# A change to a kernel

A Trainium2 kernel in Tile for eight cores. Each change is traced through the code before it is run; then its result is given, and at the end why.

## The inputs

From the reference program:

~~~python
D_MODEL = 1024
BATCH = 1
SEQ = 2048
DEPTH = 1
N_MIXERS = 2
N_DIFF_LAYERS = (DEPTH + N_MIXERS - 1) // N_MIXERS
N_RET_LAYERS = DEPTH // N_MIXERS
DIFF_HEADS = 8
DIFF_HEAD_DIM = D_MODEL // DIFF_HEADS // 2
DIFF_V_DIM = 2 * DIFF_HEAD_DIM
Q_BLOCK = 128
NUM_BUCKETS = 32
MAX_EXACT = NUM_BUCKETS // 2
MAX_DISTANCE = 128
RET_HEADS = 4
RET_QK_DIM = D_MODEL
RET_HEAD_DK = RET_QK_DIM // RET_HEADS
RET_V_DIM = 2 * D_MODEL
RET_HEAD_DV = RET_V_DIM // RET_HEADS
RET_CHUNK = 128
RET_IN_DIM = 2 * RET_QK_DIM + 2 * RET_V_DIM
N_GROUPS = 4
EXPERTS_PER_GROUP = 8
N_EXPERTS = N_GROUPS * EXPERTS_PER_GROUP
TOP_K_INNER = 2
EXPERT_FF = D_MODEL // 2
ROW_BLOCK = 128
RMS_EPS = 1e-6
SUBLN_EPS = 1e-5
kernel_name = "hybrid_diffattn_retnet_hmoe"
_drawn_inputs = setup_float32
def setup_float32(seed: int = 0) -> dict:
    key = jax.random.key(0)
    ks = jax.random.split(key, 20)
    def nrm(k, shape, scale):
        return jax.random.normal(k, shape, jnp.float32) * scale
    return {
        "x": nrm(ks[0], (BATCH, SEQ, D_MODEL), 1.0),
        "rel_bias_table": nrm(ks[1], (NUM_BUCKETS, DIFF_HEADS), 0.2),
        "norm_mix": 1.0 + nrm(ks[2], (DEPTH, D_MODEL), 0.01),
        "norm_ffn": 1.0 + nrm(ks[3], (DEPTH, D_MODEL), 0.01),
        "norm_final": 1.0 + nrm(ks[4], (D_MODEL,), 0.01),
        "diff_w_in": nrm(ks[5], (N_DIFF_LAYERS, D_MODEL, 3 * D_MODEL), D_MODEL ** -0.5),
        "diff_lambda_qk": nrm(ks[6], (N_DIFF_LAYERS, 4, DIFF_HEAD_DIM), 0.1),
        "diff_subln": 1.0 + nrm(ks[7], (N_DIFF_LAYERS, DIFF_V_DIM), 0.01),
        "diff_w_out": nrm(ks[8], (N_DIFF_LAYERS, D_MODEL, D_MODEL), D_MODEL ** -0.5),
        "ret_w_in": nrm(ks[9], (N_RET_LAYERS, D_MODEL, RET_IN_DIM), D_MODEL ** -0.5),
        "ret_w_out": nrm(ks[10], (N_RET_LAYERS, RET_V_DIM, D_MODEL), RET_V_DIM ** -0.5),
        "moe_w_group": nrm(ks[11], (DEPTH, D_MODEL, N_GROUPS), D_MODEL ** -0.5),
        "moe_b_group": nrm(ks[12], (DEPTH, N_GROUPS), 0.01),
        "moe_w_expert": nrm(ks[13], (DEPTH, D_MODEL, N_EXPERTS), D_MODEL ** -0.5),
        "moe_b_expert": nrm(ks[14], (DEPTH, N_EXPERTS), 0.01),
        "moe_w_gate": nrm(ks[15], (DEPTH, N_EXPERTS, D_MODEL, EXPERT_FF), D_MODEL ** -0.5),
        "moe_w_up": nrm(ks[16], (DEPTH, N_EXPERTS, D_MODEL, EXPERT_FF), D_MODEL ** -0.5),
        "moe_w_down": nrm(ks[17], (DEPTH, N_EXPERTS, EXPERT_FF, D_MODEL), EXPERT_FF ** -0.5),
    }
def setup_float32(seed=0):
    import zlib
    import numpy as np
    out = dict(_drawn_inputs(seed))
    spreads = {}
    factors = {'norm_mix': 3.012,
     'norm_ffn': 3.744,
     'norm_final': 5.755,
     'diff_subln': 3.761,
     'moe_b_group': 7.57,
     'moe_b_expert': 4.816}
    for name, (base, spread) in spreads.items():
        noise = np.random.default_rng([zlib.crc32(name.encode()), seed]).standard_normal(out[name].shape)
        drawn = base * np.exp(spread * noise) if base else spread * noise
        out[name] = jnp.asarray(drawn.astype(out[name].dtype))
    for name, factor in factors.items():
        out[name] = (out[name] * factor).astype(out[name].dtype)
    return out
def setup_inputs():
    return {k: jnp.asarray(v).astype(jnp.bfloat16) for k, v in setup_float32(0).items()}
~~~

## The kernel

This version passes the check below.

~~~python
import math
import ml_dtypes
import numpy as np
import concourse.bass as bass
from concourse import mybir
from concourse.kernels.custom_comms.mesh import (
    tile_mesh_allgather_device,
    tile_mesh_alltoall_device,
    tile_mesh_reducescatter_device,
)
BF = mybir.dt.bfloat16
F16 = mybir.dt.float16
F32 = mybir.dt.float32
I32 = mybir.dt.int32
ACT = mybir.ActivationFunctionType
OP = mybir.AluOpType
AX = mybir.AxisListType.X
GROUPS = [list(range(8))]
NEG = -1e30
CAP = 128
def input_shard_spec():
    eight = ("core_a", "core_b", "hbm")
    return {
        "moe_w_gate": (None, eight, None, None),
        "moe_w_up": (None, eight, None, None),
        "moe_w_down": (None, eight, None, None),
    }
def _rel_tables():
    n = np.arange(0, 256)
    nf = np.maximum(n, 16).astype(np.float32)
    large = 16 + (np.log(nf / np.float32(16)) / np.float32(math.log(8.0)) * 16).astype(np.int32)
    bucket = np.where(n < 16, n, np.minimum(large, 31))
    onehot = np.zeros((32, 384), np.float32)
    mask = np.zeros((128, 384), np.float32)
    for u in range(384):
        rel = 255 - u
        if rel < 0:
            mask[:, u] = -NEG
        else:
            onehot[bucket[rel], u] -= 1.0
            onehot[31, u] += 1.0
    return onehot.astype(ml_dtypes.bfloat16), mask
def kernel(tc, ins, outs):
    nc = tc.nc
    out = outs[0]
    x = ins["x"][0]
    onehot_np, mask_np = _rel_tables()
    c_onehot = nc.inline_tensor(onehot_np)
    c_mask = nc.inline_tensor(mask_np[:, :].copy())
    c_id32 = nc.inline_tensor(np.eye(128, dtype=np.float32))
    c_idb = nc.inline_tensor(np.eye(128).astype(ml_dtypes.bfloat16))
    c_idh = nc.inline_tensor(np.eye(128).astype(np.float16))
    lt = np.triu(np.ones((128, 128), np.float32), 1)
    c_lt = nc.inline_tensor(lt.astype(ml_dtypes.bfloat16))
    c_iota = nc.inline_tensor(np.tile(np.arange(CAP, dtype=np.float32), (128, 1)).astype(ml_dtypes.bfloat16))
    c_trash = nc.inline_tensor((1024 + np.arange(128, dtype=np.float32))[:, None].copy())
    tokc = np.zeros((128, 8, 4, 3), np.float32)
    tokc[:, :, :, 0] = np.arange(8)[None, :, None]
    tokc[:, :, :, 1] = np.arange(128)[:, None, None]
    tokc[:, :, :, 2] = 1.0
    c_tok = nc.inline_tensor(tokc.astype(ml_dtypes.bfloat16))
    c_thr = nc.inline_tensor(np.tile(128.0 * np.arange(1, 8, dtype=np.float32), (128, 1)))
    import contextlib
    pid = nc.sync.partition_id()
    apid = nc.scalar.partition_id()
    st = contextlib.ExitStack()
    with st:
        cp = st.enter_context(tc.sbuf_pool(name="const", bufs=1))
        dp = st.enter_context(tc.tile_pool(name="dram", bufs=1, space=bass.MemoryType.DRAM))
        po_ = st.enter_context(tc.sbuf_pool(name="post", bufs=1))
        po2 = st.enter_context(tc.sbuf_pool(name="post2", bufs=2))
        psT = st.enter_context(tc.psum_pool(name="psT", bufs=2))
        psQ = st.enter_context(tc.psum_pool(name="psQ", bufs=1))
        psV = st.enter_context(tc.psum_pool(name="psV", bufs=1))
        sa = contextlib.ExitStack()
        ap_ = sa.enter_context(tc.sbuf_pool(name="attn", bufs=1))
        a2 = sa.enter_context(tc.sbuf_pool(name="attn2", bufs=2))
        a4 = sa.enter_context(tc.sbuf_pool(name="attn4", bufs=4))
        psS = sa.enter_context(tc.psum_pool(name="psS", bufs=4))
        sq_ = contextlib.ExitStack()
        q1 = sq_.enter_context(tc.sbuf_pool(name="qkv1", bufs=1, side="right"))
        q2 = sq_.enter_context(tc.sbuf_pool(name="qkv2", bufs=2, side="right"))
        q6 = sq_.enter_context(tc.sbuf_pool(name="qkv6", bufs=6, side="right"))
        def bank(dt=F32, shape=(128, 512)):
            return psQ.tile(list(shape), dt, name="q")
        xt = []
        def load_x(n):
            t = q6.tile([128, 1024], BF, name="xt")
            nc.sync.dma_start(t[:], x[n * 128:(n + 1) * 128, :])
            xt.append(t)
        def const(src, shape, dt, name, pool=None):
            t = (pool or cp).tile(shape, dt, name=name)
            nc.gpsimd.dma_start(t[:], src)
            return t
        wsl = q1.tile([128, 8, 3, 128], BF, name="wsl")
        win = ins["diff_w_in"][0].rearrange("(c p) n -> p c n", p=128)
        for j in range(3):
            nc.scalar.dma_start(wsl[:, :, j, :], win[:, :, bass.ds(apid * 128 + j * 1024, 128)])
        load_x(0)
        idb = const(c_idb[:, :], [128, 128], BF, "idb")
        gmix = const(ins["norm_mix"][0].rearrange("(c p) -> p c", p=128), [128, 8], BF, "gmix")
        for n in range(1, 4):
            load_x(n)
        id32 = const(c_id32[:, :], [128, 128], F32, "id32")
        ones32 = cp.tile([128, 128], F32, name="ones32")
        nc.gpsimd.memset(ones32[:], 1.0)
        one1 = cp.tile([128, 1], F32, name="one1")
        nc.gpsimd.memset(one1[:], 1.0)
        mhalf = cp.tile([128, 16], F32, name="mhalf")
        nc.gpsimd.memset(mhalf[:], -0.5)
        gmix32 = cp.tile([128, 8], F32, name="gmix32")
        nc.vector.tensor_copy(gmix32[:], gmix[:])
        oh = const(c_onehot[:, :], [32, 384], BF, "oh", q1)
        msk = const(c_mask[:, :], [128, 384], F32, "msk", q1)
        tcol = q1.tile([32, 1], BF, name="tcol")
        nc.sync.dma_start(tcol[:], ins["rel_bias_table"][:, bass.ds(pid, 1)])
        idh = const(c_idh[:, :], [128, 128], F16, "idh")
        lq = cp.tile([128, 4, 64], BF, name="lq")
        nc.gpsimd.dma_start(lq[:].rearrange("p a b -> p (a b)"), ins["diff_lambda_qk"][0].rearrange("a b -> (a b)").partition_broadcast(128))
        gsubb = const(ins["diff_subln"][0].partition_broadcast(128), [128, 128], BF, "gsubb")
        strip = cp.tile([128, 768], F32, name="strip")
        nc.gpsimd.memset(strip[:], 0.0)
        Hd = [dp.tile([1024, 1024], BF, name=f"Hd{p}") for p in range(2)]
        acc = [dp.tile([1152, 1024], BF, name=f"acc{p}") for p in range(2)]
        skew = dp.tile([128, 384], F32, name="skew")
        with tc.high_priority():
            Wh = q1.tile([128, 8, 384], BF, name="Wh")
            Wl = q1.tile([128, 8, 384], BF, name="Wl")
            for c in range(8):
                wv = wsl[:, c, :, :].rearrange("p a b -> p (a b)")
                nc.scalar.activation(Wh[:, c, :], wv, ACT.Identity, scale=gmix32[:, c:c + 1])
                nc.vector.scalar_tensor_tensor(Wl[:, c, :], wv, gmix32[:, c:c + 1], Wh[:, c, :], op0=OP.mult, op1=OP.subtract)
        tcolb = q1.tile([32, 128], BF, name="tcolb")
        nc.vector.tensor_copy(tcolb[:], tcol[:, 0:1].to_broadcast([32, 128]))
        pb = psV.tile([128, 512], F32, name="v")
        nc.tensor.matmul(pb[:, 0:384], tcolb[:], oh[:], start=True, stop=True)
        vals = q1.tile([128, 384], F32, name="vals")
        nc.vector.tensor_tensor(vals[:], pb[:, 0:384], msk[:], op=OP.add)
        nc.sync.dma_start(skew[:, :], vals[:])
        sk = bass.AP(skew[:, :].tensor, skew[:, :].offset + 127, [[383, 128], [1, 256]])
        nc.sync.dma_start(strip[:, 512:768], sk)
        gsub = cp.tile([128, 128], F32, name="gsub")
        nc.vector.tensor_scalar(gsub[:], gsubb[:], 0.8, None, op0=OP.mult)
        lam = cp.tile([128, 4], F32, name="lam")
        lscr = cp.tile([128, 64], F32, name="lscr")
        nc.vector.tensor_tensor_reduce(lscr[:], lq[:, 0, :], lq[:, 1, :], scale=1.0, scalar=0.0, op0=OP.mult, op1=OP.add, accum_out=lam[:, 0:1])
        nc.vector.tensor_tensor_reduce(lscr[:], lq[:, 2, :], lq[:, 3, :], scale=1.0, scalar=0.0, op0=OP.mult, op1=OP.add, accum_out=lam[:, 1:2])
        nc.scalar.activation(lam[:, 0:2], lam[:, 0:2], ACT.Exp)
        nc.vector.tensor_sub(lam[:, 2:3], lam[:, 1:2], lam[:, 0:1])
        nc.vector.tensor_scalar(lam[:, 3:4], lam[:, 2:3], -0.2, None, op0=OP.add)
        neglam = lam[:, 3:4]
        x2 = [cp.tile([128, 1024], F32, name=f"x2_{p}") for p in range(2)]
        cwm = [cp.tile([128, 8, 4], F32, name=f"cwm{p}") for p in range(2)]
        ssq = q1.tile([128, 16], F32, name="ssq")
        rstd = q1.tile([128, 16], F32, name="rstd")
        sqj = q1.tile([128, 1024], BF, name="sqj")
        kh = ap_.tile([128, 2048], F16, name="kh")
        kl = ap_.tile([128, 2048], F16, name="kl")
        V = ap_.tile([128, 16, 256], F16, name="V")
        snd = [ap_.tile([128, 8, 256], F16, name=f"snd{p}") for p in range(2)]
        Q = {}
        X = {}
        def qkv_units(c):
            u = []
            sl = slice(4 * c, 4 * c + 4)
            ks = slice(512 * c, 512 * c + 512)
            st_ = {}
            def tr(n):
                if n == 0:
                    st_["xT"] = q2.tile([128, 8, 512], BF, name="xT")
                t = xt[4 * c + n]
                tp = psT.tile([128, 8, 128], BF, name="tp")
                for d in range(8):
                    nc.tensor.transpose(tp[:, d, :], t[:, d * 128:(d + 1) * 128], idb[:])
                nc.vector.tensor_copy(st_["xT"][:, :, n * 128:(n + 1) * 128], tp[:])
                nc.scalar.activation(sqj[:], t[:], ACT.Square, accum_out=ssq[:, 4 * c + n:4 * c + n + 1])
                if n == 3:
                    ms = q2.tile([128, 4], F32, name="ms")
                    nc.gpsimd.tensor_scalar(ms[:], ssq[:, sl], 1.0 / 1024, 1e-6, op0=OP.mult, op1=OP.add)
                    nc.gpsimd.tensor_tensor(rstd[:, sl], ms[:], mhalf[:, 0:4], op=OP.pow)
                    st_["dg"] = []
                    for m in range(4):
                        dg = q2.tile([128, 128], F32, name=f"dg{m % 2}")
                        nc.gpsimd.tensor_scalar(dg[:], id32[:], rstd[:, 4 * c + m:4 * c + m + 1], None, op0=OP.mult)
                        st_["dg"].append(dg)
                    for m in range(4 * c + 4, min(16, 4 * c + 8)):
                        load_x(m)
            def rb():
                prb = psT.tile([128, 512], F32, name="tp")
                for n in range(4):
                    nc.tensor.matmul(prb[:, n * 128:(n + 1) * 128], ones32[:], st_["dg"][n][:], start=True, stop=True)
                st_["rB"] = q2.tile([128, 512], F32, name="rB")
                nc.scalar.copy(st_["rB"][:], prb[:])
            def mm(jj, part):
                if part == 0:
                    st_["ps"] = bank()
                ps = st_["ps"]
                for k in range(4 * part, 4 * part + 4):
                    d, W = k // 2, (Wh, Wl)[k % 2]
                    nc.tensor.matmul(ps[:], W[:, d, jj * 128:(jj + 1) * 128], st_["xT"][:, d, :], start=(k == 0), stop=(k == 15))
                if part == 3:
                    if jj == 0:
                        Q[c] = (a2.tile([128, 512], F16, name="qh"), a2.tile([128, 512], F16, name="ql"))
                        hi, lo, sc = Q[c][0][:], Q[c][1][:], -0.125
                    else:
                        hi, lo, sc = kh[:, ks], kl[:, ks], 1.0
                    t32 = q2.tile([128, 512], F32, name="t32")
                    nc.vector.scalar_tensor_tensor(t32[:], ps[:], sc, st_["rB"][:], op0=OP.mult, op1=OP.mult)
                    nc.scalar.copy(hi, t32[:])
                    nc.gpsimd.tensor_tensor(lo, t32[:], hi, op=OP.subtract)
            def vv(n):
                ps = bank()
                for k in range(16):
                    d, W = k // 2, (Wh, Wl)[k % 2]
                    nc.tensor.matmul(ps[:, 0:128], st_["xT"][:, d, n * 128:(n + 1) * 128], W[:, d, 256:384], start=(k == 0), stop=(k == 15))
                b = 4 * c + n
                nc.scalar.activation(V[:, b, 0:128], ps[:, 0:128], ACT.Identity, scale=rstd[:, b:b + 1])
                nc.vector.scalar_tensor_tensor(V[:, b, 128:256], ps[:, 0:128], rstd[:, b:b + 1], V[:, b, 0:128], op0=OP.mult, op1=OP.subtract)
            T = [lambda n=n: tr(n) for n in range(4)]
            K = [lambda n=n: mm(1, n) for n in range(4)]
            QQ = [lambda n=n: mm(0, n) for n in range(4)]
            VV = [lambda n=n: vv(n) for n in range(4)]
            return T + K[:3] + [rb] + K[3:] + QQ + VV
        marks = {}
        SM = {}
        def s_units(i):
            nk = (i + 1) * 128
            qs = slice((i % 4) * 128, (i % 4) * 128 + 128)
            nj = (nk + 511) // 512
            st_ = {}
            def chunk(j):
                qh, ql = Q[i // 4]
                if j == 0:
                    st_["S"] = [a2.tile([128, 2048], F32, name=f"S{m}") for m in range(2)]
                    st_["sm"] = a4.tile([128, 16], F32, name="sm")
                S, sm = st_["S"], st_["sm"]
                w = min(512, nk - 512 * j)
                kk = slice(512 * j, 512 * j + w)
                ps = [psS.tile([128, 512], F32, name="s") for m in range(2)]
                for ti, (a, b) in enumerate(((qh, kh), (ql, kh), (qh, kl))):
                    for m in range(2):
                        r = slice(64 * m, 64 * m + 64)
                        marks[i] = nc.tensor.matmul(ps[m][:, 0:w], a[r, qs], b[r, kk], start=(ti == 0), stop=(ti == 2))
                for m in range(2):
                    off = max(0, 768 - (nk - 512 * j))
                    nc.vector.tensor_tensor_reduce(
                        S[m][:, kk], ps[m][:, 0:w], strip[:, off:off + w], scale=1.0,
                        scalar=(-NEG if j == 0 else sm[:, 4 * m + j - 1:4 * m + j]), op0=OP.add, op1=OP.min,
                        accum_out=sm[:, 4 * m + j:4 * m + j + 1])
                if j == nj - 1:
                    for m in range(2):
                        nc.scalar.activation(S[m][:, 0:nk], S[m][:, 0:nk], ACT.Exp, scale=-1.0, bias=sm[:, 4 * m + nj - 1:4 * m + nj], accum_out=sm[:, 10 + m:11 + m])
                    SM[i] = (S, sm)
            return [lambda j=j: chunk(j) for j in range(nj)]
        AA = {}
        def combine(i):
            nk = (i + 1) * 128
            S, sm = SM[i]
            nc.vector.reciprocal(sm[:, 12:14], sm[:, 10:12])
            nc.vector.scalar_tensor_tensor(sm[:, 14:15], sm[:, 10:11], sm[:, 13:14], neglam, op0=OP.mult, op1=OP.mult)
            A = a2.tile([128, 2048], F16, name="A")
            nd = nk if i < 6 else ((i + 1) * 11 // 16) * 128
            nc.vector.scalar_tensor_tensor(A[:, 0:nd], S[1][:, 0:nd], sm[:, 14:15], S[0][:, 0:nd], op0=OP.mult, op1=OP.add)
            if nd < nk:
                nc.gpsimd.tensor_scalar(S[1][:, nd:nk], S[1][:, nd:nk], sm[:, 14:15], None, op0=OP.mult)
                nc.gpsimd.tensor_tensor(A[:, nd:nk], S[1][:, nd:nk], S[0][:, nd:nk], op=OP.add)
            AA[i] = (A, sm)
        OO = {}
        def pv_units(i):
            st_ = {"AT": {}}
            ng = (i + 4) // 4
            def step(g):
                A, sm = AA[i]
                if g < ng:
                    AT = a2.tile([128, 4, 128], F16, name="AT")
                    st_["AT"][g] = AT
                    tp = psT.tile([128, 4, 128], F16, name="tp")
                    nb = min(4, i + 1 - 4 * g)
                    for b in range(nb):
                        nc.tensor.transpose(tp[:, b, :], A[:, (4 * g + b) * 128:(4 * g + b + 1) * 128], idh[:])
                    nc.scalar.copy(AT[:, 0:nb, :], tp[:, 0:nb, :])
                if g > 0:
                    if g == 1:
                        st_["po"] = psV.tile([128, 128], F32, name="v")
                    h = g - 1
                    for b in range(4 * h, min(i + 1, 4 * h + 4)):
                        for hl in range(2):
                            nc.tensor.matmul(st_["po"][:], st_["AT"][h][:, b - 4 * h, :], V[:, b, hl * 128:(hl + 1) * 128], start=(b == 0 and hl == 0), stop=(b == i and hl == 1))
                if g == ng:
                    po = st_["po"]
                    o = a2.tile([128, 2, 128], F32, name="o")
                    ohl = a2.tile([128, 256], F16, name="ohl")
                    nc.scalar.activation(o[:, 0, :], po[:], ACT.Square, scale=sm[:, 12:13], accum_out=sm[:, 15:16])
                    s2 = a4.tile([128, 3], F32, name="s2")
                    nc.gpsimd.tensor_scalar(s2[:, 0:1], sm[:, 15:16], 1.0 / 128, 1e-5, op0=OP.mult, op1=OP.add)
                    nc.gpsimd.tensor_tensor(s2[:, 1:2], s2[:, 0:1], mhalf[:, 0:1], op=OP.pow)
                    nc.gpsimd.tensor_tensor(s2[:, 2:3], s2[:, 1:2], sm[:, 12:13], op=OP.mult)
                    nc.vector.scalar_tensor_tensor(o[:, 1, :], po[:], s2[:, 2:3], gsub[:], op0=OP.mult, op1=OP.mult)
                    nc.scalar.copy(ohl[:, 0:128], o[:, 1, :])
                    nc.vector.tensor_tensor(ohl[:, 128:256], o[:, 1, :], ohl[:, 0:128], op=OP.subtract)
                    OO[i] = ohl
            return [lambda g=g: step(g) for g in range(ng + 1)]
        def otr(i):
            ohl = OO[i]
            tp = psT.tile([128, 4, 128], F16, name="tp")
            for h in range(2):
                nc.tensor.transpose(tp[:, h, :], ohl[:, h * 128:(h + 1) * 128], idh[:])
            nc.scalar.copy(snd[i // 8][:, i % 8, :], tp[:, 0:2, :].rearrange("p a b -> p (a b)"))
        SYNC = mybir.DependencyInfo(mybir.DependencyClass.Sync, mybir.DependencyReason.DATA)
        def after(inst, target):
            tc.add_manual_dep(getattr(inst, "ins", inst), getattr(target, "ins", target).name, SYNC, reason="dma order")
        def late_consts(tg, tg2):
            nonlocal gffn, gfin, wr, br, woutb, xr, ltb, iota, trash, thr, R, onesb
            woutb = cp.tile([128, 8, 1024], BF, name="woutb")
            d = nc.sync.dma_start(woutb[:], ins["diff_w_out"][0].rearrange("(h v) n -> v h n", v=128))
            after(d, tg)
            xr = []
            for p in range(2):
                t = cp.tile([128, 1024], BF, name=f"xr{p}")
                d = nc.sync.dma_start(t[:], x[bass.ds(pid * 128 + p * 1024, 128), :])
                after(d, tg)
                xr.append(t)
            gffn = const(ins["norm_ffn"][0].partition_broadcast(128), [128, 1024], BF, "gffn")
            gfin = const(ins["norm_final"][:].partition_broadcast(128), [128, 1024], BF, "gfin")
            wr = cp.tile([128, 8, 36], F32, name="wr")
            nc.gpsimd.dma_start(wr[:, :, 0:4], ins["moe_w_group"][0].rearrange("(c p) e -> p c e", p=128))
            nc.gpsimd.dma_start(wr[:, :, 4:36], ins["moe_w_expert"][0].rearrange("(c p) e -> p c e", p=128))
            br = cp.tile([128, 36], BF, name="br")
            nc.gpsimd.dma_start(br[:, 0:4], ins["moe_b_group"][0].partition_broadcast(128))
            nc.gpsimd.dma_start(br[:, 4:36], ins["moe_b_expert"][0].partition_broadcast(128))
            onesb = cp.tile([128, 128], BF, name="onesb")
            nc.gpsimd.memset(onesb[:], 1.0)
            ltb = const(c_lt[:, :], [128, 128], BF, "ltb")
            iota = const(c_iota[:, :], [128, CAP], BF, "iota")
            trash = const(c_trash[:, :], [128, 1], F32, "trash")
            thr = const(c_thr[:, :], [128, 7], F32, "thr")
            R = []
            for p in range(2):
                t = cp.tile([128, 8, 4, 5], BF, name=f"R{p}")
                nc.gpsimd.dma_start(t[:, :, :, 0:3], c_tok[:, :, :, :])
                R.append(t)
            zt = po_.tile([128, 1024], BF, name="hb")
            nc.vector.memset(zt[:], 0.0)
            for p in range(2):
                d = nc.sync.dma_start(acc[p][:, :].rearrange("(g q) n -> q g n", q=128), zt[:].unsqueeze(1).to_broadcast([128, 9, 1024]))
                after(d, tg2)
        gffn = gfin = wr = br = woutb = xr = ltb = iota = trash = thr = R = onesb = None
        RCV = {}
        def post_a2a(p):
            rcv = po_.tile([128, 8, 256], F16, name="rcv")
            RCV[p] = rcv
            tile_mesh_alltoall_device(tc, rcv[:], snd[p][:], replica_groups=GROUPS)
        def post_out(p, hf, part):
            rcv = RCV[p]
            if part == 0:
                RCV["ps"] = bank()
            ps = RCV["ps"]
            if True:
                for h in range(4 * part, 4 * part + 4):
                    for l in range(2):
                        marks["o", p, hf] = nc.tensor.matmul(ps[:], rcv[:, h, l * 128:(l + 1) * 128], woutb[:, h, hf * 512:(hf + 1) * 512], start=(h == 0 and l == 0), stop=(h == 7 and l == 1))
            if part == 1:
                nc.vector.tensor_tensor(x2[p][:, hf * 512:(hf + 1) * 512], ps[:], xr[p][:, hf * 512:(hf + 1) * 512], op=OP.add)
        HN = {}
        def post_norm(p):
            r = po2.tile([128, 24], F32, name="r")
            hb = po_.tile([128, 1024], BF, name="hb")
            nc.scalar.activation(hb[:], x2[p][:], ACT.Square, accum_out=r[:, 0:1])
            nc.gpsimd.tensor_scalar(r[:, 1:2], r[:, 0:1], 1.0 / 1024, 1e-6, op0=OP.mult, op1=OP.add)
            nc.gpsimd.tensor_tensor(r[:, 2:3], r[:, 1:2], mhalf[:, 0:1], op=OP.pow)
            hn = po_.tile([128, 1024], F32, name="hn")
            nc.vector.scalar_tensor_tensor(hn[:], x2[p][:], r[:, 2:3], gffn[:], op0=OP.mult, op1=OP.mult)
            nc.scalar.copy(hb[:], hn[:])
            HN[p] = (r, hb, hn)
            hv = Hd[p][:, :].rearrange("(r q) n -> r q n", r=8)
            tile_mesh_allgather_device(tc, hv, hb[:], "R q n -> S R q n", replica_groups=GROUPS, stream="hb")
        def post_route(p):
            r, hb, hn = HN[p]
            hT = po_.tile([128, 8, 128], F32, name="hT")
            for q in range(2):
                tp = psT.tile([128, 4, 128], F32, name="tp")
                for d in range(4):
                    nc.tensor.transpose(tp[:, d, :], hn[:, (4 * q + d) * 128:(4 * q + d + 1) * 128], id32[:])
                nc.vector.tensor_copy(hT[:, 4 * q:4 * q + 4, :], tp[:])
            pl = bank()
            for d in range(8):
                nc.tensor.matmul(pl[:, 0:36], hT[:, d, :], wr[:, d, :], start=(d == 0), stop=(d == 7))
            L = po2.tile([128, 36], F32, name="L")
            nc.vector.tensor_tensor(L[:], pl[:, 0:36], br[:], op=OP.add)
            nc.vector.tensor_reduce(r[:, 3:4], L[:, 0:4], axis=AX, op=OP.max)
            nc.vector.tensor_scalar(r[:, 4:5], r[:, 3:4], -1.0, None, op0=OP.mult)
            ge = po2.tile([128, 8], F32, name="ge")
            nc.scalar.activation(ge[:, 0:4], L[:, 0:4], ACT.Exp, bias=r[:, 4:5], accum_out=r[:, 5:6])
            nc.vector.reciprocal(r[:, 6:7], r[:, 5:6])
            nc.vector.tensor_scalar(ge[:, 4:8], L[:, 0:4], r[:, 3:4], 1e30, op0=OP.is_lt, op1=OP.mult)
            sel = po2.tile([128, 4, 8], F32, name="sel")
            nc.vector.tensor_tensor(sel[:], L[:, 4:36].rearrange("p (g e) -> p g e", g=4), ge[:, 4:8].unsqueeze(2).to_broadcast([128, 4, 8]), op=OP.subtract)
            selv = sel[:].rearrange("p g e -> p (g e)")
            nc.vector.max(r[:, 8:16], selv)
            nc.vector.tensor_sub(r[:, 16:17], r[:, 9:10], r[:, 8:9])
            nc.scalar.activation(r[:, 17:18], r[:, 16:17], ACT.Exp)
            nc.vector.tensor_scalar(r[:, 18:19], r[:, 17:18], 1.0, None, op0=OP.add)
            nc.vector.reciprocal(r[:, 19:20], r[:, 18:19])
            nc.vector.tensor_tensor(r[:, 20:21], r[:, 19:20], r[:, 6:7], op=OP.mult)
            nc.vector.tensor_tensor(r[:, 21:22], r[:, 20:21], r[:, 17:18], op=OP.mult)
            cw = po2.tile([128, 32], F32, name="cw")
            cw2 = po2.tile([128, 32], F32, name="cw2")
            nc.vector.tensor_scalar(cw[:], selv, r[:, 8:9], r[:, 20:21], op0=OP.is_equal, op1=OP.mult)
            nc.vector.tensor_scalar(cw2[:], selv, r[:, 9:10], r[:, 21:22], op0=OP.is_equal, op1=OP.mult)
            cws = po2.tile([128, 8, 4], F32, name="cws")
            nc.vector.tensor_tensor(cws[:].rearrange("p a b -> p (a b)"), cw[:], cw2[:], op=OP.add)
            tile_mesh_alltoall_device(tc, cwm[p][:], cws[:], replica_groups=GROUPS)
        lists = {}
        def moe_list(p):
            CW = cwm[p]
            mk = po2.tile([128, 8, 4], BF, name="mk")
            nc.vector.tensor_scalar(mk[:], CW[:], 0.0, None, op0=OP.is_gt)
            nc.vector.tensor_copy(R[p][:, :, :, 3], CW[:])
            nc.vector.tensor_tensor(R[p][:, :, :, 4], CW[:], R[p][:, :, :, 3], op=OP.subtract)
            pa = psT.tile([128, 2, 32], F32, name="tp")
            mkv = mk[:].rearrange("p g e -> p (g e)")
            nc.tensor.matmul(pa[:, 0, :], ltb[:], mkv, start=True, stop=True)
            nc.tensor.matmul(pa[:, 1, :], onesb[:], mkv, start=True, stop=True)
            tot = po2.tile([128, 8, 4], F32, name="tot")
            nc.vector.tensor_copy(tot[:].rearrange("p g e -> p (g e)"), pa[:, 1, :])
            inc = po2.tile([128, 8, 4], F32, name="inc")
            zz = po2.tile([128, 8], F32, name="zz")
            nc.vector.memset(zz[:], 0.0)
            for e in range(4):
                nc.vector.tensor_tensor_scan(inc[:, :, e], tot[:, :, e], zz[:], 0.0, op0=OP.add, op1=OP.add)
            pos = po2.tile([128, 8, 4], F32, name="pos")
            nc.vector.tensor_tensor(pos[:], inc[:], tot[:], op=OP.subtract)
            posv = pos[:].rearrange("p g e -> p (g e)")
            nc.vector.tensor_tensor(posv, pa[:, 0, :], posv, op=OP.add)
            nc.vector.scalar_tensor_tensor(posv, posv, 1.0, mkv, op0=OP.add, op1=OP.mult)
            nc.vector.tensor_scalar(posv, posv, -1.0, None, op0=OP.add)
            ov = po2.tile([128, 12], F32, name="ov")
            nc.vector.tensor_reduce(ov[:, 0:1], inc[:, 7, :], axis=AX, op=OP.max)
            nc.vector.tensor_scalar(ov[:, 1:8], thr[:], ov[:, 0:1], None, op0=OP.is_lt)
            nc.vector.tensor_reduce(ov[:, 8:9], ov[:, 1:8], axis=AX, op=OP.add)
            ovi = po2.tile([128, 1], I32, name="ovi")
            nc.vector.tensor_copy(ovi[:], ov[:, 8:9])
            lists[p] = (pos, ovi)
        def dispatch(p, e, pos, m2, m4):
            ohs = m2.tile([128, 8, CAP], BF, name="ohs")
            nc.vector.tensor_tensor(ohs[:], iota[:].unsqueeze(1).to_broadcast([128, 8, CAP]), pos[:, :, e:e + 1].to_broadcast([128, 8, CAP]), op=OP.is_equal)
            pl = psT.tile([128, 8], F32, name="tp")
            for g in range(8):
                nc.tensor.matmul(pl[:, 0:5], ohs[:, g, :], R[p][:, g, e, :], start=(g == 0), stop=(g == 7))
            tl = m4.tile([128, 8], F32, name="tl")
            nc.vector.tensor_copy(tl[:, 0:5], pl[:, 0:5])
            ii = m4.tile([128, 4], F32, name="ii")
            gi = m4.tile([128, 2], I32, name="gi")
            nc.vector.scalar_tensor_tensor(ii[:, 0:1], tl[:, 0:1], 128.0, tl[:, 1:2], op0=OP.mult, op1=OP.add)
            nc.vector.tensor_scalar(ii[:, 1:2], tl[:, 2:3], -1.0, 1.0, op0=OP.mult, op1=OP.add)
            nc.vector.scalar_tensor_tensor(ii[:, 1:2], ii[:, 1:2], trash[:, 0:1], ii[:, 0:1], op0=OP.mult, op1=OP.add)
            nc.vector.tensor_tensor(ii[:, 2:3], tl[:, 3:4], tl[:, 4:5], op=OP.add)
            nc.vector.tensor_copy(gi[:], ii[:, 0:2])
            xe = m4.tile([128, 1024], BF, name="xe")
            nc.gpsimd.indirect_dma_start(
                out=xe[:], out_offset=None, in_=Hd[p][:, :],
                in_offset=bass.IndirectOffsetOnAxis(ap=gi[:, 0:1], axis=0))
            return xe, ii, gi
        def compute(p, e, d, m2):
            wg, wu, wd = ew[e]
            xe, ii, gi = d
            tp = psT.tile([128, 8, 128], BF, name="tp")
            for d_ in range(8):
                nc.tensor.transpose(tp[:, d_, :], xe[:, d_ * 128:(d_ + 1) * 128], idb[:])
            xeT = m2.tile([128, 8, CAP], BF, name="xeT")
            nc.vector.tensor_copy(xeT[:], tp[:])
            pg = psE.tile([128, 512], F32, name="e")
            pu = psE.tile([128, 512], F32, name="e")
            for f in range(4):
                for d_ in range(8):
                    nc.tensor.matmul(pg[:, f * 128:(f + 1) * 128], wg[:, d_, f * 128:(f + 1) * 128], xeT[:, d_, :], start=(d_ == 0), stop=(d_ == 7))
            for f in range(4):
                for d_ in range(8):
                    nc.tensor.matmul(pu[:, f * 128:(f + 1) * 128], wu[:, d_, f * 128:(f + 1) * 128], xeT[:, d_, :], start=(d_ == 0), stop=(d_ == 7))
            sg = m2.tile([128, 512], BF, name="sg")
            nc.scalar.activation(sg[:], pg[:], ACT.Silu)
            hT = m2.tile([128, 4, CAP], BF, name="hTe")
            nc.vector.tensor_tensor(hT[:].rearrange("p a b -> p (a b)"), pu[:], sg[:], op=OP.mult)
            ys = m2.tile([128, 1024], BF, name="ys")
            for hf in range(2):
                py = psE.tile([128, 512], F32, name="e")
                for f in range(4):
                    nc.tensor.matmul(py[:], hT[:, f, :], wd[:, f, hf * 512:(hf + 1) * 512], start=(f == 0), stop=(f == 3))
                nc.scalar.activation(ys[:, hf * 512:(hf + 1) * 512], py[:], ACT.Identity, scale=ii[:, 2:3])
            nc.gpsimd.indirect_dma_start(
                out=acc[p][:, :], out_offset=bass.IndirectOffsetOnAxis(ap=gi[:, 1:2], axis=0),
                in_=ys[:], in_offset=None, compute_op=OP.add)
        def overflow(p, m2, m4, mc):
            pos, ovi = lists[p]
            nb = nc.values_load(ovi[0:1, 0:1], min_val=0, max_val=7)
            posb = po2.tile([128, 8, 4], F32, name="posb")
            nc.vector.tensor_copy(posb[:], pos[:])
            with tc.If(nb > 0):
                with tc.For_i(0, nb, 1):
                    nc.vector.tensor_scalar(posb[:], posb[:], -128.0, None, op0=OP.add)
                    for e in range(4):
                        compute(p, e, dispatch(p, e, posb, m2, m4), mc)
        def final(p, m1):
            accS = cp.tile([128, 8, 1024], BF, name="woutb")
            tile_mesh_alltoall_device(tc, accS[:], acc[p][0:1024, :], "R (S q) n -> S q R n", replica_groups=GROUPS, stream="fin")
            x3 = po_.tile([128, 1024], F32, name="hn")
            r = po2.tile([128, 24], F32, name="r")
            for hf in range(2):
                ps = psE.tile([128, 512], F32, name="e")
                for s_ in range(8):
                    nc.tensor.matmul(ps[:], idb[:], accS[:, s_, hf * 512:(hf + 1) * 512], start=(s_ == 0), stop=(s_ == 7))
                nc.vector.tensor_tensor(x3[:, hf * 512:(hf + 1) * 512], ps[:], x2[p][:, hf * 512:(hf + 1) * 512], op=OP.add)
            fin = po_.tile([128, 1024], BF, name="hb")
            nc.scalar.activation(fin[:], x3[:], ACT.Square, accum_out=r[:, 0:1])
            nc.gpsimd.tensor_scalar(r[:, 1:2], r[:, 0:1], 1.0 / 1024, 1e-6, op0=OP.mult, op1=OP.add)
            nc.gpsimd.tensor_tensor(r[:, 2:3], r[:, 1:2], mhalf[:, 0:1], op=OP.pow)
            nc.vector.scalar_tensor_tensor(fin[:], x3[:], r[:, 2:3], gfin[:], op0=OP.mult, op1=OP.mult)
            every = m1.tile([128, 8, 1024], BF, name="every")
            tile_mesh_allgather_device(tc, every[:], fin[:], "R p f -> S p R f", replica_groups=GROUPS, stream="fin")
            ov = out[0].rearrange("(a r q) n -> a q r n", a=2, r=8)
            nc.sync.dma_start(ov[p], every[:])
        ew = {}
        def load_expert(pool, e, tg=None):
            g_ = pool.tile([128, 8, 512], BF, name=f"wg{e}")
            u_ = pool.tile([128, 8, 512], BF, name=f"wu{e}")
            d_ = pool.tile([128, 4, 1024], BF, name=f"wd{e}")
            ds = [nc.sync.dma_start(g_[:], ins["moe_w_gate"][0, e].rearrange("(c p) f -> p c f", p=128)),
                  nc.sync.dma_start(u_[:], ins["moe_w_up"][0, e].rearrange("(c p) f -> p c f", p=128)),
                  nc.sync.dma_start(d_[:], ins["moe_w_down"][0, e].rearrange("(c p) f -> p c f", p=128))]
            if tg is not None:
                for d in ds:
                    after(d, tg)
            ew[e] = (g_, u_, d_)
        def rr(*lists_):
            total = max(len(l) for l in lists_)
            done = [0] * len(lists_)
            for k in range(total):
                for n, l in enumerate(lists_):
                    want = ((k + 1) * len(l) + total - 1) // total
                    while done[n] < want:
                        l[done[n]]()
                        done[n] += 1
        order = [0, 1, 2, 3, 4, 5, 6, 7, 11, 10, 9, 15, 14, 13, 12, 8]
        PE_ONLY = {mybir.EngineType.PE}
        fill = {}
        for c, first in ((1, 0), (2, 4), (3, 8)):
            n = 4 if c < 3 else 3
            u = qkv_units(c)
            for k in range(n):
                fill[first + k] = u[k * len(u) // n:(k + 1) * len(u) // n]
        def out_units(p):
            return [lambda hf=hf, part=part: post_out(p, hf, part) for hf in range(2) for part in range(2)]
        dd = {}
        sr = contextlib.ExitStack()
        def late_pool():
            sq_.close()
            r1 = sr.enter_context(tc.sbuf_pool(name="ew", bufs=1, side="right", reuse_waits="tile"))
            load_expert(r1, 0)
            load_expert(r1, 1)
            return (sr.enter_context(tc.sbuf_pool(name="m2", bufs=2, side="right", reuse_waits="tile")),
                    sr.enter_context(tc.sbuf_pool(name="m4", bufs=4, side="right", reuse_waits="tile")))
        with tc.manual_schedule(engines=PE_ONLY):
            for f in qkv_units(0):
                f()
            n_t = len(order)
            for k in range(n_t + 3):
                cur = order[k] if k < n_t else None
                prev = order[k - 1] if 1 <= k <= n_t else None
                old = order[k - 2] if 2 <= k < n_t + 2 else None
                anc = order[k - 3] if 3 <= k else None
                if prev is not None:
                    combine(prev)
                units = [s_units(cur) if cur is not None else [], pv_units(old) if old is not None else [], list(fill.get(k, []))]
                if anc is not None:
                    pos_ = min(len(units[1]), 2)
                    units[1].insert(pos_, lambda anc=anc: otr(anc))
                if k == 12:
                    units[2] += out_units(0)
                if k == 14:
                    units[2] += [lambda: post_route(0)]
                if k == 17:
                    units[2] += [lambda: moe_list(0)]
                rr(*[u for u in units if u])
                if k == 4:
                    late_consts(marks[0], marks[3])
                if k == 10:
                    post_a2a(0)
                    m2, m4 = late_pool()
                if k == 12:
                    post_norm(0)
        for e in range(4):
            dd[0, e] = dispatch(0, e, lists[0][0], m2, m4)
        sa.close()
        with contextlib.ExitStack() as sm_:
            m1 = sm_.enter_context(tc.sbuf_pool(name="m1", bufs=1))
            mc = sm_.enter_context(tc.sbuf_pool(name="mc", bufs=2))
            psE = sm_.enter_context(tc.psum_pool(name="psE", bufs=4))
            post_a2a(1)
            for f in out_units(1):
                f()
            post_norm(1)
            post_route(1)
            load_expert(m1, 2, marks["o", 1, 0])
            load_expert(m1, 3, marks["o", 1, 0])
            for e in range(4):
                compute(0, e, dd[0, e], mc)
            overflow(0, m2, m4, mc)
            moe_list(1)
            for e in range(4):
                dd[1, e] = dispatch(1, e, lists[1][0], m2, m4)
            final(0, m1)
            for e in range(4):
                compute(1, e, dd[1, e], mc)
            overflow(1, m2, m4, mc)
            final(1, m1)
        sr.close()
~~~

## The check

Each version is built for the chip and then run in the instruction-level simulator with its race detector on. The run must end, and the outputs must be finite and agree with the reference within bounds. A version can fail by a data race, a semaphore race, a deadlock, NaN or inf, wrong values, a read of memory that it has not written, or a refusal by the build. The simulator fills memory that was never written with NaN and refuses most reads of bytes that still belong to an earlier tile. Tile gives a tile its slot at its first write; tiles of one tag take their slots in the order in which the code first writes them, while other ready work may be reordered; a deadlock over slots is found when the kernel is built. The race detector takes semaphore waits and drains, with what follows from them, as order. Queue order serves between TensorE's matmuls and transposes, except in the row-tile case below; on another engine it does not order a compute instruction's write after an earlier compute instruction's read, whatever the distance. It also counts as data races, when nothing orders them, two engines on one PSUM bank and 32-partition quadrant, reads included; two matmuls from different row tiles of one tiling mode into one bank and quadrant; and two Pool instructions in which different Q7 cores both read or both write the same 16 partitions, the cores being counted from each operand's start partition. A wait on an engine's compute instruction covers its earlier compute instructions. Most reads of SBUF or PSUM bytes last written under another tensor's name are refused, padding included.

## Change 1, to the kernel above

~~~diff
--- before.py
+++ after.py
@@ -80,14 +80,8 @@
         sq_ = contextlib.ExitStack()
         q1 = sq_.enter_context(tc.sbuf_pool(name="qkv1", bufs=1, side="right"))
         q2 = sq_.enter_context(tc.sbuf_pool(name="qkv2", bufs=2, side="right"))
-        q6 = sq_.enter_context(tc.sbuf_pool(name="qkv6", bufs=6, side="right"))
         def bank(dt=F32, shape=(128, 512)):
             return psQ.tile(list(shape), dt, name="q")
-        xt = []
-        def load_x(n):
-            t = q6.tile([128, 1024], BF, name="xt")
-            nc.sync.dma_start(t[:], x[n * 128:(n + 1) * 128, :])
-            xt.append(t)
         def const(src, shape, dt, name, pool=None):
             t = (pool or cp).tile(shape, dt, name=name)
             nc.gpsimd.dma_start(t[:], src)
@@ -96,11 +90,13 @@
         win = ins["diff_w_in"][0].rearrange("(c p) n -> p c n", p=128)
         for j in range(3):
             nc.scalar.dma_start(wsl[:, :, j, :], win[:, :, bass.ds(apid * 128 + j * 1024, 128)])
-        load_x(0)
+        xr = []
+        for p in range(2):
+            t = cp.tile([128, 1024], BF, name=f"xr{p}")
+            nc.sync.dma_start(t[:], x[bass.ds(pid * 128 + p * 1024, 128), :])
+            xr.append(t)
         idb = const(c_idb[:, :], [128, 128], BF, "idb")
         gmix = const(ins["norm_mix"][0].rearrange("(c p) -> p c", p=128), [128, 8], BF, "gmix")
-        for n in range(1, 4):
-            load_x(n)
         id32 = const(c_id32[:, :], [128, 128], F32, "id32")
         ones32 = cp.tile([128, 128], F32, name="ones32")
         nc.gpsimd.memset(ones32[:], 1.0)
@@ -108,6 +104,30 @@
         nc.gpsimd.memset(one1[:], 1.0)
         mhalf = cp.tile([128, 16], F32, name="mhalf")
         nc.gpsimd.memset(mhalf[:], -0.5)
+        ssq = q1.tile([128, 2], F32, name="ssq")
+        rs2 = q1.tile([128, 2], F32, name="rs2")
+        rstd = q1.tile([128, 16], F32, name="rstd")
+        sqj = q1.tile([128, 1024], BF, name="sqj")
+        xT = [q1.tile([128, 8, 1024], BF, name=f"xT{p}") for p in range(2)]
+        xs = [q1.tile([128, 8, 128], BF, name=f"xs{p}") for p in range(2)]
+        row = q1.tile([1, 256], F32, name="row")
+        rows = q1.tile([1, 8, 256], F32, name="rows")
+        with tc.high_priority():
+            for p in range(2):
+                nc.scalar.activation(sqj[:], xr[p][:], ACT.Square, accum_out=ssq[:, p:p + 1])
+                tp = psT.tile([128, 8, 128], BF, name="tp")
+                for d in range(8):
+                    nc.tensor.transpose(tp[:, d, :], xr[p][:, d * 128:(d + 1) * 128], idb[:])
+                nc.vector.tensor_copy(xs[p][:], tp[:])
+            nc.gpsimd.tensor_scalar(rs2[:], ssq[:], 1.0 / 1024, 1e-6, op0=OP.mult, op1=OP.add)
+            nc.gpsimd.tensor_tensor(rs2[:], rs2[:], mhalf[:, 0:2], op=OP.pow)
+            tr_ = psT.tile([128, 256], F32, name="tp")
+            for p in range(2):
+                nc.tensor.transpose(tr_[0:1, p * 128:(p + 1) * 128], rs2[:, p:p + 1], id32[:])
+            nc.vector.tensor_copy(row[:], tr_[0:1, :])
+            tile_mesh_allgather_device(tc, xT[0][:], xs[0][:].rearrange("p a b -> p (a b)"), "R p f -> S p R f", replica_groups=GROUPS, stream="x0")
+            tile_mesh_allgather_device(tc, rows[:], row[:], "R p f -> S p R f", replica_groups=GROUPS, stream="x1")
+            tile_mesh_allgather_device(tc, xT[1][:], xs[1][:].rearrange("p a b -> p (a b)"), "R p f -> S p R f", replica_groups=GROUPS, stream="x0")
         gmix32 = cp.tile([128, 8], F32, name="gmix32")
         nc.vector.tensor_copy(gmix32[:], gmix[:])
         oh = const(c_onehot[:, :], [32, 384], BF, "oh", q1)
@@ -151,9 +171,6 @@
         neglam = lam[:, 3:4]
         x2 = [cp.tile([128, 1024], F32, name=f"x2_{p}") for p in range(2)]
         cwm = [cp.tile([128, 8, 4], F32, name=f"cwm{p}") for p in range(2)]
-        ssq = q1.tile([128, 16], F32, name="ssq")
-        rstd = q1.tile([128, 16], F32, name="rstd")
-        sqj = q1.tile([128, 1024], BF, name="sqj")
         kh = ap_.tile([128, 2048], F16, name="kh")
         kl = ap_.tile([128, 2048], F16, name="kl")
         V = ap_.tile([128, 16, 256], F16, name="V")
@@ -165,39 +182,25 @@
             sl = slice(4 * c, 4 * c + 4)
             ks = slice(512 * c, 512 * c + 512)
             st_ = {}
-            def tr(n):
-                if n == 0:
-                    st_["xT"] = q2.tile([128, 8, 512], BF, name="xT")
-                t = xt[4 * c + n]
-                tp = psT.tile([128, 8, 128], BF, name="tp")
-                for d in range(8):
-                    nc.tensor.transpose(tp[:, d, :], t[:, d * 128:(d + 1) * 128], idb[:])
-                nc.vector.tensor_copy(st_["xT"][:, :, n * 128:(n + 1) * 128], tp[:])
-                nc.scalar.activation(sqj[:], t[:], ACT.Square, accum_out=ssq[:, 4 * c + n:4 * c + n + 1])
-                if n == 3:
-                    ms = q2.tile([128, 4], F32, name="ms")
-                    nc.gpsimd.tensor_scalar(ms[:], ssq[:, sl], 1.0 / 1024, 1e-6, op0=OP.mult, op1=OP.add)
-                    nc.gpsimd.tensor_tensor(rstd[:, sl], ms[:], mhalf[:, 0:4], op=OP.pow)
-                    st_["dg"] = []
-                    for m in range(4):
-                        dg = q2.tile([128, 128], F32, name=f"dg{m % 2}")
-                        nc.gpsimd.tensor_scalar(dg[:], id32[:], rstd[:, 4 * c + m:4 * c + m + 1], None, op0=OP.mult)
-                        st_["dg"].append(dg)
-                    for m in range(4 * c + 4, min(16, 4 * c + 8)):
-                        load_x(m)
+            p_, r0 = c // 2, 4 * (c % 2)
+            def xTd(d):
+                return xT[p_][:, r0:r0 + 4, d * 128:(d + 1) * 128]
             def rb():
                 prb = psT.tile([128, 512], F32, name="tp")
+                nc.tensor.matmul(prb[:], ones32[0:1, :], rows[0:1, r0:r0 + 4, p_ * 128:(p_ + 1) * 128], start=True, stop=True)
+                st_["rB"] = q1.tile([128, 512], F32, name="rB")
+                nc.scalar.copy(st_["rB"][:], prb[:])
+                prc = psT.tile([128, 4], F32, name="tp")
                 for n in range(4):
-                    nc.tensor.matmul(prb[:, n * 128:(n + 1) * 128], ones32[:], st_["dg"][n][:], start=True, stop=True)
-                st_["rB"] = q2.tile([128, 512], F32, name="rB")
-                nc.scalar.copy(st_["rB"][:], prb[:])
+                    nc.tensor.matmul(prc[:, n:n + 1], rows[0:1, r0 + n, p_ * 128:(p_ + 1) * 128], ones32[0:1, 0:1], start=True, stop=True)
+                nc.vector.tensor_copy(rstd[:, 4 * c:4 * c + 4], prc[:])
             def mm(jj, part):
                 if part == 0:
                     st_["ps"] = bank()
                 ps = st_["ps"]
                 for k in range(4 * part, 4 * part + 4):
                     d, W = k // 2, (Wh, Wl)[k % 2]
-                    nc.tensor.matmul(ps[:], W[:, d, jj * 128:(jj + 1) * 128], st_["xT"][:, d, :], start=(k == 0), stop=(k == 15))
+                    nc.tensor.matmul(ps[:], W[:, d, jj * 128:(jj + 1) * 128], xTd(d), start=(k == 0), stop=(k == 15))
                 if part == 3:
                     if jj == 0:
                         Q[c] = (a2.tile([128, 512], F16, name="qh"), a2.tile([128, 512], F16, name="ql"))
@@ -212,15 +215,14 @@
                 ps = bank()
                 for k in range(16):
                     d, W = k // 2, (Wh, Wl)[k % 2]
-                    nc.tensor.matmul(ps[:, 0:128], st_["xT"][:, d, n * 128:(n + 1) * 128], W[:, d, 256:384], start=(k == 0), stop=(k == 15))
+                    nc.tensor.matmul(ps[:, 0:128], xT[p_][:, r0 + n, d * 128:(d + 1) * 128], W[:, d, 256:384], start=(k == 0), stop=(k == 15))
                 b = 4 * c + n
                 nc.scalar.activation(V[:, b, 0:128], ps[:, 0:128], ACT.Identity, scale=rstd[:, b:b + 1])
                 nc.vector.scalar_tensor_tensor(V[:, b, 128:256], ps[:, 0:128], rstd[:, b:b + 1], V[:, b, 0:128], op0=OP.mult, op1=OP.subtract)
-            T = [lambda n=n: tr(n) for n in range(4)]
             K = [lambda n=n: mm(1, n) for n in range(4)]
             QQ = [lambda n=n: mm(0, n) for n in range(4)]
             VV = [lambda n=n: vv(n) for n in range(4)]
-            return T + K[:3] + [rb] + K[3:] + QQ + VV
+            return K[:3] + [rb] + K[3:] + QQ + VV
         marks = {}
         SM = {}
         def s_units(i):
@@ -310,16 +312,10 @@
         def after(inst, target):
             tc.add_manual_dep(getattr(inst, "ins", inst), getattr(target, "ins", target).name, SYNC, reason="dma order")
         def late_consts(tg, tg2):
-            nonlocal gffn, gfin, wr, br, woutb, xr, ltb, iota, trash, thr, R, onesb
+            nonlocal gffn, gfin, wr, br, woutb, ltb, iota, trash, thr, R, onesb
             woutb = cp.tile([128, 8, 1024], BF, name="woutb")
             d = nc.sync.dma_start(woutb[:], ins["diff_w_out"][0].rearrange("(h v) n -> v h n", v=128))
             after(d, tg)
-            xr = []
-            for p in range(2):
-                t = cp.tile([128, 1024], BF, name=f"xr{p}")
-                d = nc.sync.dma_start(t[:], x[bass.ds(pid * 128 + p * 1024, 128), :])
-                after(d, tg)
-                xr.append(t)
             gffn = const(ins["norm_ffn"][0].partition_broadcast(128), [128, 1024], BF, "gffn")
             gfin = const(ins["norm_final"][:].partition_broadcast(128), [128, 1024], BF, "gfin")
             wr = cp.tile([128, 8, 36], F32, name="wr")
@@ -344,7 +340,7 @@
             for p in range(2):
                 d = nc.sync.dma_start(acc[p][:, :].rearrange("(g q) n -> q g n", q=128), zt[:].unsqueeze(1).to_broadcast([128, 9, 1024]))
                 after(d, tg2)
-        gffn = gfin = wr = br = woutb = xr = ltb = iota = trash = thr = R = onesb = None
+        gffn = gfin = wr = br = woutb = ltb = iota = trash = thr = R = onesb = None
         RCV = {}
         def post_a2a(p):
             rcv = po_.tile([128, 8, 256], F16, name="rcv")
@@ -490,7 +486,7 @@
             nc.gpsimd.indirect_dma_start(
                 out=acc[p][:, :], out_offset=bass.IndirectOffsetOnAxis(ap=gi[:, 1:2], axis=0),
                 in_=ys[:], in_offset=None, compute_op=OP.add)
-        def overflow(p, m2, m4, mc):
+        def overflow(p, m2, mo, mc):
             pos, ovi = lists[p]
             nb = nc.values_load(ovi[0:1, 0:1], min_val=0, max_val=7)
             posb = po2.tile([128, 8, 4], F32, name="posb")
@@ -499,7 +495,7 @@
                 with tc.For_i(0, nb, 1):
                     nc.vector.tensor_scalar(posb[:], posb[:], -128.0, None, op0=OP.add)
                     for e in range(4):
-                        compute(p, e, dispatch(p, e, posb, m2, m4), mc)
+                        compute(p, e, dispatch(p, e, posb, m2, mo), mc)
         def final(p, m1):
             accS = cp.tile([128, 8, 1024], BF, name="woutb")
             tile_mesh_alltoall_device(tc, accS[:], acc[p][0:1024, :], "R (S q) n -> S q R n", replica_groups=GROUPS, stream="fin")
@@ -594,23 +590,32 @@
         with contextlib.ExitStack() as sm_:
             m1 = sm_.enter_context(tc.sbuf_pool(name="m1", bufs=1))
             mc = sm_.enter_context(tc.sbuf_pool(name="mc", bufs=2))
+            mo = sm_.enter_context(tc.sbuf_pool(name="mo", bufs=1))
             psE = sm_.enter_context(tc.psum_pool(name="psE", bufs=4))
             post_a2a(1)
-            for f in out_units(1):
-                f()
-            post_norm(1)
-            post_route(1)
-            load_expert(m1, 2, marks["o", 1, 0])
-            load_expert(m1, 3, marks["o", 1, 0])
-            for e in range(4):
-                compute(0, e, dd[0, e], mc)
-            overflow(0, m2, m4, mc)
-            moe_list(1)
-            for e in range(4):
-                dd[1, e] = dispatch(1, e, lists[1][0], m2, m4)
-            final(0, m1)
-            for e in range(4):
-                compute(1, e, dd[1, e], mc)
-            overflow(1, m2, m4, mc)
+            touch = po2.tile([1, 8], F16, name="touch")
+            t1 = nc.vector.tensor_copy(touch[:], RCV[1][0:1, 0, 0:8])
+            load_expert(m1, 2, t1)
+            load_expert(m1, 3, t1)
+            overflow(0, m2, mo, mc)
+            with tc.manual_schedule(engines=PE_ONLY):
+                compute(0, 0, dd[0, 0], mc)
+                for f in out_units(1):
+                    f()
+                post_norm(1)
+                compute(0, 1, dd[0, 1], mc)
+                post_route(1)
+                compute(0, 2, dd[0, 2], mc)
+                moe_list(1)
+                for e in range(3):
+                    dd[1, e] = dispatch(1, e, lists[1][0], m2, m4)
+                compute(0, 3, dd[0, 3], mc)
+                dd[1, 3] = dispatch(1, 3, lists[1][0], m2, m4)
+                compute(1, 0, dd[1, 0], mc)
+                compute(1, 1, dd[1, 1], mc)
+                final(0, m1)
+                compute(1, 2, dd[1, 2], mc)
+                compute(1, 3, dd[1, 3], mc)
+            overflow(1, m2, mo, mc)
             final(1, m1)
         sr.close()
~~~

### Trace

1. Hunks in order:
 - Pool `q6` and `load_x` go.
 - `xr0/xr1` (bf16 [128,1024], `cp`) load at the start through `pid`.
 - New `q1` tiles: `ssq`, `rs2`, `rstd`, `sqj`, `xT0/xT1`, `xs0/xs1`, `row`, `rows`. A priority block squares, transposes into psT tag `tp`, and runs three allgathers (streams x0, x1, x0).
 - The old `ssq/rstd/sqj` and `tr` go. `rb` uses K=1 matmuls, `rB` moves to `q1`, and `mm`/`vv` read `xT`.
 - `late_consts` loses `xr`.
 - `overflow` takes pool `mo`.
 - The tail adds `mo` and `touch`, moves `overflow(0)` ahead of the computes, and fixes PE order.

2. Space at the attention peak, bytes per partition.
 - `cp`: `woutb` 16384, `x2` 8192, `xr` 4096, `gffn`+`gfin` 4096, `strip` 3072, `wr` 1152, the rest about 4970; about 41960.
 - `post` 14336. `post2` about 2920.
 - `attn` 4096+4096+8192+8192 = 24576. `attn2` 25088×2 = 50176. `attn4` 304. Left side about 134270.
 - `q1`: `wsl`, `Wh`, `Wl` 18432; `oh`, `msk`, `tcolb`, `vals`, `tcol` 4098; `xT` 32768; `xs` 4096; `row` 1024; `rows` 8192; `sqj` 2048; `rB` 2048; small 80; total 72786. `q2` keeps only `t32`, 4096. Right side 76882.
 - Sum about 211150 against about 212,800 (about 208 KiB). About 1.6 KiB stays free. Rounding small tiles to 32 bytes costs about 0.4 KiB. It fits, though narrowly.

3. Later space. The right side becomes `ew` 49152 + `m2` 4096 + `m4` about 8400, less than 76882. After `sa.close()` the left holds 59.2 KB + `m1` 64 KiB + `mc` 12288 + `mo` about 2.1 KB. With the right side that is near 200 KB and closes.

4. Does the gathered layout match the reads? `tp[:, d, :]` is the transpose of 128 columns, so `xs[p]` holds feature d·128+partition at free position d·128+q. The gather "R p f -> S p R f" puts rank R's row at `xT[p][:, R, :]`, and rank R loaded tokens p·1024+R·128. For c=0: `p_`=0, `r0`=0, tokens 0 to 511. For c=1: `r0`=4, tokens 512 to 1023. For c=3: `p_`=1, `r0`=4, tokens 1536 to 2047. `xTd(d)` is [128,4,128] with a step of 1024 elements, ordered by token, 512 columns into one bank. `vv(n)` takes `r0 + n`, tokens 128·(4c+n). All agree. The output stays `ps[:]` [128,512] against a three-dim moving operand; element counts match, and no printed line demands equal rank.

5. Are the scales right? `ssq[:, p]` gets the sum of squares of `xr[p]`; `rs2` becomes (mean+eps)^-0.5 on Pool, both operands from partition 0. Transposing `rs2[:, p:p+1]` ([128,1]) against `id32` gives [1,128] in `tr_[0:1, p*128:...]`. Only row 0 is written and only row 0 is copied, so no NaN is read. `rows[0, R, p*128+q]` is the scale of token p·1024+R·128+q. `rb` broadcasts with `ones32[0:1, :]` (K=1, M=128, N=512, one fp32 bank). `prc` takes `rows` as the stationary [1,128] and `ones32[0:1, 0:1]` as the moving, giving [128,1] per column. Four start/stop groups share a bank, each finished at once; the Trainium skill's PSUM page says `first_mm` clears bits, not data, so earlier columns survive.

6. Row tiles: K=1 starts at partition 0, while other psT users have K=128. Between users of one slot stands a vector or scalar read that waits for the matmuls, and the next writer waits for that read. All K=1 matmuls sit on row tile 0. No pair across row tiles is left unordered.

7. First writers: `idb`, `id32`, `ones32` and `mhalf` are written above the block. `xr` is written by its DMA and read by the Square, the transposes and later `post_out`; the name is no longer reset to None nor nonlocal. `rstd[:, 4c..4c+3]` is written in `rb`, ahead of `VV` in the unit list. `xT` bytes come from the gather under that name.

8. Can single-buffered `rB` stall? `rb(c+1)` writes it after both `t32` reads of chunk c. Those need matmuls earlier in PE order, since fills run c=1 at k=0..3, c=2 at 4..7, c=3 at 8..10. `t32` keeps two slots. `prb` and `prc` are two psT tiles, and the scalar copy frees the first. No cycle. Units per chunk are now 12, split 3 per k or 4 per k; chunk 3 ends at k=10, before i=15 at k=11 and before `sq_.close()` in `late_pool`.

9. Collectives: three more, the same order on each core, none under a condition. `x0` runs twice without a data dependence between the runs, so could one run's increment serve the other's wait? The body of `tile_mesh_allgather_device` is not printed, so that stays open. The default stream in the old code also carries `post_a2a(1)` after an independent `cws` exchange. The one-partition `rows` gather uses the same pattern as `every`, with p=1.

10. Tail, `m4` with four slots: `dd[0,0..3]` fill them. `overflow(0)` now runs while they live, and takes its `tl/ii/gi/xe` from `mo`, so it needs none of those slots. In its loop each e dispatches, then computes, before the next e, so one slot suffices. It reads `ew[2]`, `ew[3]`, whose loads stand above and wait on `t1`. `t1` reads `RCV[1]`, written by `post_a2a(1)` above the block; `rcv` slot 0 was freed by `out_units(0)`. No cycle.

11. PE order in the manual block: `compute(0,0..2)` precede `dd[1,0..2]`, and `compute(0,3)` precedes `dd[1,3]`, so the release of each new slot depends on PE work that comes earlier. `final(0)` takes tag `woutb`, released by `out_units(1)`; `hn`, released by `post_route(1)`'s transposes; and `hb`, after its gather. Its alltoall needs `acc[0]` from `compute(0,3)`, which is earlier. `moe_list(1)` waits on `cwm[1]`, sent in `post_route(1)`, earlier on every core. psE serves four tiles per compute, each read out before reuse.

12. Scatter-adds: `overflow(0)` and `compute(0,e)` both accumulate into `acc[0]`. Both name the one DRAM tile, so tracked dependencies put waits between them, which is what the skill's DMA page requires for accumulating DMAs. Order alters rounding only.

13. Weighing: no certain fault was found. The riskiest new access is the moving read of `xT[p_]` straight after a peer-written gather; the layout in step 4 and its tracked write close it. Remaining doubts are the narrow SBUF total and the back-to-back `x0` stream. The forecast is a pass.

Verdict before the run: it passes the check (chance of passing: 70 in 100).

### Result

The version passed the check.

## Why change 1 passed

A near version deadlocked:

~~~text
concourse.bass_interp.DeadlockException: Deadlock detected!
Tile woutb_3786 (needed by I-3789, InstRemoteDMABroadcastHostgenTriggerAnt from custom_comms/mesh.py::135) is waiting for a slot of tag 'woutb' (without tag= or offset=, a tile's tag is its name) of pool 'const' (bufs=1); all of that tag's slots are held by woutb_733.
Tile ii_2507 (needed by I-2480, BassTileConditionalBlock from kernel.py::494) is waiting for a slot of tag 'ii' (without tag= or offset=, a tile's tag is its name) of pool 'm4' (bufs=4); all of that tag's slots are held by ii_2347, ii_2371, ii_2395, ii_2419.
[cut]
~~~

From that version to this one:

~~~diff
--- before.py
+++ after.py
@@ -487,5 +487,5 @@
                 out=acc[p][:, :], out_offset=bass.IndirectOffsetOnAxis(ap=gi[:, 1:2], axis=0),
                 in_=ys[:], in_offset=None, compute_op=OP.add)
-        def overflow(p, m2, m4, mc):
+        def overflow(p, m2, mo, mc):
             pos, ovi = lists[p]
             nb = nc.values_load(ovi[0:1, 0:1], min_val=0, max_val=7)
@@ -496,5 +496,5 @@
                     nc.vector.tensor_scalar(posb[:], posb[:], -128.0, None, op0=OP.add)
                     for e in range(4):
-                        compute(p, e, dispatch(p, e, posb, m2, m4), mc)
+                        compute(p, e, dispatch(p, e, posb, m2, mo), mc)
         def final(p, m1):
             accS = cp.tile([128, 8, 1024], BF, name="woutb")
@@ -591,4 +591,5 @@
             m1 = sm_.enter_context(tc.sbuf_pool(name="m1", bufs=1))
             mc = sm_.enter_context(tc.sbuf_pool(name="mc", bufs=2))
+            mo = sm_.enter_context(tc.sbuf_pool(name="mo", bufs=1))
             psE = sm_.enter_context(tc.psum_pool(name="psE", bufs=4))
             post_a2a(1)
@@ -597,5 +598,5 @@
             load_expert(m1, 2, t1)
             load_expert(m1, 3, t1)
-            overflow(0, m2, m4, mc)
+            overflow(0, m2, mo, mc)
             with tc.manual_schedule(engines=PE_ONLY):
                 compute(0, 0, dd[0, 0], mc)
@@ -616,5 +617,5 @@
                 compute(1, 2, dd[1, 2], mc)
                 compute(1, 3, dd[1, 3], mc)
-            overflow(1, m2, m4, mc)
+            overflow(1, m2, mo, mc)
             final(1, m1)
         sr.close()
~~~

The easiest place to break was the moved call `overflow(0, ...)`. It now stands before `compute(0, 0, dd[0, 0], mc)`. At that point the four `dispatch(0, e, ...)` calls already hold all four slots of `ii`, `gi` and `xe` in `m4` (bufs=4), and these tiles are still to be read by computes written later.

The near version dispatched from `m4` inside the loop. Its message says so: `ii_2507`, needed by `BassTileConditionalBlock`, waits for a slot of tag `ii` in pool `m4`, all four held. The holders are the `ii` tiles of `dd[0, 0]` to `dd[0, 3]`, the only four `ii` tiles that the code takes from `m4` before the block. Tiles of one tag get slots in code order and an `If` block is scheduled as one unit, so the block waits for computes placed after it. Those computes cannot go first: their `xeT`, `sg`, `hTe` and `ys` share tags of `mc` with the block's own computes, whose first writes come earlier in the code. The second waiter, `woutb_3786` in `const`, is the tile of `final`; likely it follows, since the old `woutb` is released only by `out_units(1)` in that same later block.

In the passing version the line `mo = sm_.enter_context(tc.sbuf_pool(name="mo", bufs=1))` and `dispatch(p, e, posb, m2, mo)` give the loop its own slots. Each `dispatch` there is followed by its `compute`, so one slot suffices. In the kernel before the change, `overflow(0, m2, m4, mc)` came after all four computes, which had released `m4`.

On a chip. No chip run of this version is shown, and a pass in the simulator leaves that open.

The trace in hindsight. The forecast was right. Step 10 decided it: `overflow(0)` "now runs while they live", takes its tiles from `mo`, and one slot suffices because each dispatch is followed by its compute. That is the near version's fault, closed by the right line. Step 11 closed the other named tag, `woutb`, by its release in `out_units(1)`.

Step 8 miscounts the units: a chunk now has 13, not 12 (four `K`, one `rb`, four `QQ`, four `VV`), split 3, 3, 3, 4 for chunks 1 and 2 and 4, 4, 5 for chunk 3. Its conclusion stands, since chunk 3 still ends at k=10. 

Step 9 rested on the body of `tile_mesh_allgather_device`, which is not printed; the pass settles the two `x0` runs for this checker only. The narrow space total of step 2 is settled by the build.

To carry over. When a block that allocates from a rotating pool is moved ahead of the consumers of tiles already filling that pool, count the pool's live slots at the new place and check that no holder waits on work written later.
